# A change to a kernel

A Trainium2 kernel in raw Bass for eight cores. Each change is traced through the code before it is run; then its result is given, and at the end why.

## The inputs

From the reference program:

~~~python
D_MODEL = 1024
BATCH = 8
SEQ = 2048
DEPTH = 4
N_META = 16
EXPAND = 2
D_INNER = EXPAND * D_MODEL
POOL_WINDOWS = (2, 4, 8, 16)
N_POOL_GROUPS = len(POOL_WINDOWS)
POOL_GROUP = D_INNER // N_POOL_GROUPS
GLA_HEADS = 4
GLA_DK_TOTAL = D_INNER // 2
GLA_DK = GLA_DK_TOTAL // GLA_HEADS
GLA_DV = D_INNER // GLA_HEADS
GATE_RANK = 16
GATE_TAU = 16.0
CHUNK = 64
EPS = 1e-6
N_POOL_LAYERS = (DEPTH + 1) // 2
N_GLA_LAYERS = DEPTH // 2
GLA_IN = 2 * GLA_DK_TOTAL + 2 * D_INNER + GATE_RANK
kernel_name = "hybrid_pool_gla_meta_trunk"
def setup_inputs(seed: int = 0) -> dict:
    key = jax.random.key(seed)
    ks = jax.random.split(key, 16)
    f32 = jnp.float32
    nrm = lambda k, shape, s: jax.random.normal(k, shape, f32) * s
    return {
        "x": nrm(ks[0], (BATCH, SEQ, D_MODEL), 1.0),
        "meta": nrm(ks[1], (N_META, D_MODEL), 1.0),
        "final_norm": 1.0 + nrm(ks[2], (D_MODEL,), 0.02),
        "pool_norm": 1.0 + nrm(ks[3], (N_POOL_LAYERS, D_MODEL), 0.02),
        "pool_w_in": nrm(ks[4], (N_POOL_LAYERS, D_MODEL, 2 * D_INNER), D_MODEL ** -0.5),
        "pool_w_grp": nrm(ks[5], (N_POOL_LAYERS, N_POOL_GROUPS, POOL_GROUP, POOL_GROUP), POOL_GROUP ** -0.5),
        "pool_scale": 1.0 + nrm(ks[6], (N_POOL_LAYERS, D_INNER), 0.02),
        "pool_w_out": nrm(ks[7], (N_POOL_LAYERS, D_INNER, D_MODEL), D_INNER ** -0.5),
        "gla_norm": 1.0 + nrm(ks[8], (N_GLA_LAYERS, D_MODEL), 0.02),
        "gla_w_in": nrm(ks[9], (N_GLA_LAYERS, D_MODEL, GLA_IN), D_MODEL ** -0.5),
        "gla_w_gate2": nrm(ks[10], (N_GLA_LAYERS, GATE_RANK, GLA_DK_TOTAL), GATE_RANK ** -0.5),
        "gla_b_gate": nrm(ks[11], (N_GLA_LAYERS, GLA_DK_TOTAL), 0.1),
        "gla_head_norm": 1.0 + nrm(ks[12], (N_GLA_LAYERS, D_INNER), 0.02),
        "gla_w_out": nrm(ks[13], (N_GLA_LAYERS, D_INNER, D_MODEL), D_INNER ** -0.5),
    }
~~~

## The kernel

This version passes the check below. Parts that the changes do not touch are left out, as marked.

~~~python
from contextlib import ExitStack
import numpy as np
import concourse.bass as bass
import concourse.mybir as mybir
from concourse.bass_utils import run_bass_kernel_spmd
F32 = mybir.dt.float32
BF16 = mybir.dt.bfloat16
AF = mybir.ActivationFunctionType
ALU = mybir.AluOpType
D = 1024
SEQ = 2048
NMETA = 16
L = SEQ + NMETA
# ... lines 14 to 17 left out
GROUPS = ((0, 3, 2, 1), (1, 3, 2, 0))
OPEN = 3
BLOCKS = [(0, 144)] + [(144 + 256 * k, 256) for k in range(7)] + [(1936, 128)]
NB = len(BLOCKS)
CHUNKS = [[(0, 16), (16, 128)]] + [[(0, 128), (128, 128)]] * 7 + [[(0, 128)]]
FIRST = [0] + [2 * b for b in range(1, NB)]
T = [(li, g, b) for li in range(4) for g in range(4) for b in range(NB)]
NT = len(T)
# ... lines 26 to 29 left out
    def up(self, key, by=1):
        self.n += by
        assert key not in self.val and (self.seen is None or self.seen[key] == self.n)
        self.val[key] = self.n
        return self.sem, by
    def at(self, key):
        return self.sem, (1 if self.seen is None else self.seen[key])
def is_pool(t):
    return 0 <= t < NT and T[t][0] % 2 == 0
# ... lines 39 to 48 left out
OUT_AT = {}
for _t in range(NT):
    OUT_AT.setdefault(_t + lag(_t), []).append(_t)
def norm_of(t, d):
    for u in (t - d, t - d - 1):
        if 0 <= u < NT and T[u][1] == 3 and lag(u) == t - d - u + 1:
            return T[u][0] + 1, T[u][2]
    return None
# ... lines 57 to 65 stand in the diff
def folds(t, half):
    if not 0 <= t < NT:
        return None
    li, g, b = T[t]
    ui = 4 * li + g + 1
# ... lines 71 to 76 left out
    li, g, b = T[t]
    ui = 4 * li + g + 1
# ... lines 79 to 89 left out
def host_consts():
    c = np.zeros((128, 512), np.float32)
    c[:, 0:128] = c[:, 128:256] = np.triu(np.ones((128, 128), np.float32))
    inv = np.ones((4, 16), np.float32)
    for g, w in enumerate(WINS):
        for t in range(16):
            inv[g, t] = float(w) / min(t + 1, w)
    c[:, 256:320] = inv.reshape(1, 64)
    c[:, 320:336] = (np.arange(128)[:, None] % 32 <= np.arange(16)[None, :])
    return c
def program(nc, seen):
# ... lines 101 to 106 stand in the diff
    wg2p = dt("wg2p", [2, 128, 1024])
    cst = dt("cst", [128, 512])
    out = nc.dram_tensor("out", [128, 8 * SEQ], F32, kind="ExternalOutput").ap()
    es = ExitStack()
# ... lines 111 to 117 stand in the diff
    tri4 = sb("tri4", [128, 16], BF16)
    seg = sb("seg", [128, 512], BF16)
    ones = sb("ones", [128, 128], BF16)
    invw = sb("invw", [128, 64], F32)
    vec = sb("vec", [128, 80], F32)
    nbias = sb("nbias", [128, 16], F32)
    gT = sb("gT", [128, 40], F32)
    epsc = sb("epsc", [128, 1], F32)
# ... lines 126 to 134 stand in the diff
    base = nc.sbuf_base - ARENA
    over = lambda name, lo, dtype, shape: nc.alloc_sbuf_tensor_at(name, shape, dtype, offset=base + lo)
# ... lines 137 to 159 left out
    PS = [E(nc.psum_tensor("ps%d" % i, [128, 512], F32)) for i in range(8)]
    SIG = {}
    def signal(name):
        SIG[name] = Signal(E(nc.semaphore(name)), None if seen is None else seen[name])
        return SIG[name]
    consts_set, consts_in, seg_set, wglr_in = [signal(k) for k in ("consts_set", "consts_in", "seg_set", "wglr_in")]
    x_in = [signal("x_in%d" % b) for b in range(NB)]
    stored = [signal("stored%d" % b) for b in range(NB)]
# ... lines 168 to 170 left out
    z_full, u_full, out_full, fold_full, stat_full, rank_full = [signal(k) for k in ("z_full", "u_full", "out_full", "fold_full", "stat_full", "rank_full")]
    gate_full, k_full, q_full, v_full, att_full, core_full, kv_full, row_full = [
        signal(k) for k in ("gate_full", "k_full", "q_full", "v_full", "att_full", "core_full", "kv_full", "row_full")]
    sig_step, u_out, fold_out, sq_done, sqh_done, rstd_step, rank_out = [
        signal(k) for k in ("sig_step", "u_out", "fold_out", "sq_done", "sqh_done", "rstd_step", "rank_out")]
    gate_exp, gate_ln, ek_done, eq_done, v_out, sb_done, o2_done, rs_step = [
        signal(k) for k in ("gate_exp", "gate_ln", "ek_done", "eq_done", "v_out", "sb_done", "o2_done", "rs_step")]
    y_gated, f_step, added, hn_done, sz_gated, am_done, k_done, q_done, s_done, yt_done, scan_done = [
        signal(k) for k in ("y_gated", "f_step", "added", "hn_done", "sz_gated", "am_done", "k_done", "q_done", "s_done", "yt_done", "scan_done")]
    halo, chain, sums, sql_done, os_step, y_scaled, el_done = [
        signal(k) for k in ("halo", "chain", "sums", "sql_done", "os_step", "y_scaled", "el_done")]
# ... lines 182 to 194 stand in the diff
    def lo_of(t):
        return NMETA if T[t][0] == 3 and T[t][2] == 0 else 0
# ... lines 197 to 220 left out
    def out_bank(now, gg):
        if is_pool(now):
            return 4 + (4 * now + gg) % 3
        if now >= NT:
            return (6, 2, 4, 3)[gg]
        if T[now][2] == NB - 1:
            return (4, 6, 7, 2)[gg]
        return ((6, 2, 7, 4) if summed(now) or scaled(now) or T[now][1] == 3 else (6, 7, 4, 2))[gg]
    def k_bank(t):
# ... lines 230 to 237 stand in the diff
            for s, key in left[b]:
                h.wait_ge(*s.at(key))
            left[b] = list(drained)
            return PS[b]
        def z(t, halves=(0, 1)):
            li, g, b = T[t]
            ui, s = 4 * li + g, g % 2
            c0, n = BLOCKS[b]
            pool = li % 2 == 0
            if by_token(t):
# ... lines 248 to 254 stand in the diff
                    ins.then_inc(*z_full.up((t, c)))
                return
            for k in halves:
                if b == 0:
# ... lines 259 to 265 stand in the diff
                    for kc in range(8):
                        w = (Wt[s][1][:, :].rearrange("p (k kc n) -> p k kc n", k=2, kc=8)[:, k, kc, f * 128:(f + 1) * 128] if pool else
                             Wt[s][2][:, :].rearrange("p (kc n) -> p kc n", kc=8)[:, kc, (2 * k + f) * 128:(2 * k + f + 1) * 128])
                        ins = h.matmul(pz[:, f, :], lhsT=w, rhs=hnT[:, kc, c0:c0 + n], start=kc == 0, stop=kc == 7)
                ins.then_inc(*z_full.up((t, k)))
        def u(t):
            li, g, b = T[t]
            ui, s = 4 * li + g, g % 2
            c0, n = BLOCKS[b]
            Wc = Wt[s][0][:, :].rearrange("p (kc n) -> p kc n", kc=8)
            for k in range(2):
# ... lines 277 to 283 stand in the diff
                    for kc in range(8):
                        ins = h.matmul(pu[:, f, :], lhsT=Wc[:, kc, (2 * k + f) * 128:(2 * k + f + 1) * 128], rhs=hnT[:, kc, c0:c0 + n],
                                       start=kc == 0, stop=kc == 7)
                ins.then_inc(*u_full.up((t, k)))
        def outp(t, now):
            li, g, b = T[t]
            ui, s = 4 * li + g, g % 2
            n, lo = BLOCKS[b][1], lo_of(t)
            w = n - lo
            Wo = Wt[s][2 if li % 2 == 0 else 3][:, :].rearrange("p (oc n) -> p oc n", oc=4)
            if b == 0:
                for q in range(4):
                    h.wait_ge(*(w_in[s][2][q].at((ui, "o")) if li % 2 == 0 else wo_scaled.at((ui, q))))
            if by_token(t):
                for landed in outputs_in(t):
# ... lines 299 to 307 stand in the diff
                        ins = h.matmul(po[:, f, :], lhsT=Wo[:, kc, (2 * gg + f) * 128:(2 * gg + f + 1) * 128], rhs=Y[t % 3][:, kc, lo:n],
                                       start=kc == 0, stop=kc == 3)
                ins.then_inc(*out_full.up((t, gg)))
        def fold(ui, mt, p):
# ... lines 312 to 314 left out
            if mt == 0:
                for q in ((2, 3) if ui == 0 else (0, 1)):
                    h.wait_ge(*w_in[1 if ui == 0 else s][2][q].at((ui, "g")))
            if mt % 4 == 0:
                for q in range(2):
                    h.wait_ge(*w_in[s][3][mt // 2 + q].at((ui, "u")))
            bank(p, (fold_out, (ui, mt)))
            for fc in range(4):
# ... lines 323 to 339 stand in the diff
                    ins = h.matmul(PS[p][32 * q:32 * q + 32, 0:n], lhsT=Wglr[:, 2 * q + e_, :], rhs=hnT[:, 2 * q + e_, c0:c0 + n], start=e_ == 0, stop=e_ == 1)
            ins.then_inc(*rank_full.up(lb))
        def gates(t):
            li, g, b = T[t]
            c0, n = BLOCKS[b]
# ... lines 345 to 350 left out
            for dc in range(2):
                ins = h.matmul(pg[:, dc, :], lhsT=wg2[:, (g % 2) * 256 + dc * 128:(g % 2) * 256 + (dc + 1) * 128], rhs=glrT[:, c0:c0 + n], start=True, stop=True)
            ins.then_inc(*gate_full.up(t))
        def qk(t, which):
            li, g, b = T[t]
            ui, s = 4 * li + g, g % 2
            c0, n = BLOCKS[b]
            i = GW[which]
            Wm = Wt[s][0][:, 2048 * i:2048 * i + 2048].rearrange("p (kc n) -> p kc n", kc=8)
            if b == 0:
# ... lines 361 to 367 stand in the diff
            for dc in range(2):
                for kc in range(8):
                    ins = h.matmul(pq[:, dc, :], lhsT=Wm[:, kc, dc * 128:(dc + 1) * 128], rhs=hnT[:, kc, c0:c0 + n], start=kc == 0, stop=kc == 7)
            ins.then_inc(*(k_full if which == "k" else q_full).up(t))
        def v(t, c):
            li, g, b = T[t]
            ui, s = 4 * li + g, g % 2
            c0 = BLOCKS[b][0] + CHUNKS[b][c][0]
# ... lines 376 to 409 left out
        def core(t, c):
# ... lines 411 to 427 left out
            for ec in range(4):
                ins = h.matmul(po[:, ec, :], lhsT=vb[gc % 3][:, ec * 128:(ec + 1) * 128], rhs=am[par][:, o:o + m], start=True, stop=first)
                if not first:
                    for dc in range(2):
                        ins = h.matmul(po[:, ec, :], lhsT=Sb[(gc + 1) % 2][dc][:, ec * 128:(ec + 1) * 128], rhs=qe[par][:, dc, o:o + m], start=False, stop=dc == 1)
            ins.then_inc(*core_full.up((t, c)))
        def rows(t):
            n, lo = BLOCKS[T[t][2]][1], lo_of(t)
            h.wait_ge(*os_step.at((t, len(CHUNKS[T[t][2]]) - 1, 1)))
            bank(5, (rs_step, (t, 0)))
            h.matmul(PS[5][:, lo:n], lhsT=ones[:], rhs=os_[:, lo:n], start=True, stop=True).then_inc(*row_full.up(t))
        h.wait_ge(*consts_set.at("ones"))
        for _ in range(72):
            h.matmul(PS[0][:, 0:128], lhsT=ones[:], rhs=ones[:], start=True, stop=True)
# ... lines 442 to 458 stand in the diff
            if is_pool(t):
                if rb:
                    rank(rb, 3)
# ... lines 462 to 469 stand in the diff
                    outp(t0, t)
# ... lines 471 to 516 left out
    def scalar(h):
# ... lines 518 to 541 left out
        def u_evict(t, k):
# ... lines 543 to 552 left out
            for f in range(2):
                h.activation(out=U[t % 2][:, 2 * k + f, 16:16 + n], in_=pu[:, f, :], func=AF.Copy,
                             scale=pscale(li // 2, GROUPS[li // 2][g] * 4 + 2 * k + f)).then_inc(*u_out.up((t, 2 * k + f)))
        def fold_evict(ui, mt, p):
            h.wait_ge(*fold_full.at((ui, mt)))
# ... lines 558 to 582 stand in the diff
            h.activation(out=r, in_=r, func=AF.Exp, scale=-0.5).then_inc(*rstd_step.up(lb + (1,)))
        def rank_evict(lb, p):
            c0, n = BLOCKS[lb[1]]
            h.wait_ge(*rank_full.at(lb))
            h.activation(out=glrT[:, c0:c0 + n], in_=PS[p][:, 0:n], func=AF.Copy).then_inc(*rank_out.up(lb))
# ... lines 588 to 637 left out
        def row_a(t):
            n, lo = BLOCKS[T[t][2]][1], lo_of(t)
            h.wait_ge(*row_full.at(t))
            h.activation(out=rs[:, lo:n], in_=PS[5][:, lo:n], func=AF.Ln, scale=1.0 / 512, bias=epsc[:, 0:1]).then_inc(*rs_step.up((t, 0)))
        def row_b(t):
            n, lo = BLOCKS[T[t][2]][1], lo_of(t)
            h.wait_ge(*rs_step.at((t, 0)))
            h.activation(out=rs[:, lo:n], in_=rs[:, lo:n], func=AF.Exp, scale=-0.5).then_inc(*rs_step.up((t, 1)))
        squares((0, 0))
# ... lines 647 to 684 stand in the diff
                gates1(t + 1)
            if is_pool(t):
# ... lines 687 to 689 left out
                    rank_evict(rb, 3)
# ... lines 691 to 698 stand in the diff
                if is_gla(t + 1):
# ... lines 700 to 740 left out
    def vector(h):
        def gate_y(t, k):
# ... lines 743 to 749 stand in the diff
            n, w = BLOCKS[b][1], win(t)
# ... lines 751 to 753 left out
            if w == 2:
                h.wait_ge(*y_gated.at((t, 1)))
                h.scalar_tensor_tensor(out=y, in0=F[:, :, 16:16 + n], scalar=0.5, in1=y, op0=ALU.mult, op1=ALU.mult).then_inc(*f_step.up((t, "y")))
                return
            if b == 0:
# ... lines 759 to 762 left out
                h.tensor_tensor(out=F[:, :, 16:32], in0=F[:, :, 16:32], in1=iw, op=ALU.mult).then_inc(*f_step.up((t, "first")))
                h.wait_ge(*f_step.at((t, "first")))
            h.scalar_tensor_tensor(out=F[:, :, 16:16 + n], in0=F[:, :, 16:16 + n], scalar=1.0 / w, in1=U[t % 2][:, :, 16:16 + n],
                                   op0=ALU.mult, op1=ALU.subtract).then_inc(*f_step.up((t, "f")))
# ... lines 767 to 790 stand in the diff
            h.wait_ge(*gate_ln.at(t))
            if t == 9 * 4:
                h.wait_ge(*seg_set.at(0))
            if is_gla(t - 1):
                h.wait_ge(*el_done.at((t - 1, len(CHUNKS[T[t - 1][2]]) - 1)))
                h.wait_ge(*q_done.at(t - 1))
            if n == 256:
                h.tensor_tensor_scan(out=Eq[:, :, :].rearrange("p a b -> p (a b)"), data0=seg[:, :], data1=la[:, :, :].rearrange("p a b -> p (a b)"),
                                     initial=0.0, op0=ALU.mult, op1=ALU.add).then_inc(*scan_done.up(t))
# ... lines 800 to 804 left out
        def gate_sz(t, k):
# ... lines 806 to 809 left out
            if by_token(t):
# ... lines 811 to 814 left out
                h.tensor_tensor(out=zt[k][:, :], in0=PS[k][:, :], in1=s, op=ALU.mult).then_inc(*sz_gated.up((t, k)))
# ... lines 816 to 822 stand in the diff
            n = BLOCKS[b][1]
# ... lines 824 to 874 left out
        def gate_out(t, c):
# ... lines 876 to 878 left out
            if by_token(t):
                h.wait_ge(*rt_step.at((t, c, 1)))
                h.wait_ge(*sz_gated.at((t, c)))
                h.scalar_tensor_tensor(out=yT[c][:, :], in0=PS[5][:, :], scalar=rt[:, c:c + 1], in1=zt[c][:, :],
                                       op0=ALU.mult, op1=ALU.mult).then_inc(*yt_done.up((t, c)))
# ... lines 884 to 889 left out
                    h.wait_ge(*landed)
# ... lines 891 to 925 stand in the diff
            if early and not (is_pool(t) and lb):
                mean(t - 1)
            if is_pool(t):
                if lb:
                    normalize(lb, range(8))
# ... lines 931 to 946 stand in the diff
                    scale_k(t + 1)
                    scale_q(t + 1)
# ... lines 949 to 965 stand in the diff
                for t0, gg in adds[1:]:
                    add(t0, gg, out_bank(t, gg))
                if len(CHUNKS[T[t][2]]) > 1:
                    state(t, 1)
                if is_gla(t + 1) and T[t][2] < NB - 1:
# ... lines 971 to 991 stand in the diff
        return {2: "d" if T[t][2] else "d0", 4: 1, 8: 2, 16: 3}[win(t)]
    def chain_out(t):
# ... lines 994 to 996 left out
        if w == 8:
# ... lines 998 to 1017 stand in the diff
            p, col = (POOL_PART if (ui // 4) % 2 == 0 else GLA_PART)[what]
            h.dma_start(out=Wt[s][p][:, 1024 * q:1024 * q + 1024],
                        in_=wpack[ui][:, col + 1024 * q:col + 1024 * q + 1024]).then_inc(*w_in[s][p][q].up((ui, what), 16))
# ... lines 1021 to 1094 left out
        def row_sums(t, c):
# ... lines 1096 to 1101 left out
            h.tensor_tensor(out=o2s[:, :, 0:m], in0=o2[:, 0:2, 0:m], in1=o2[:, 2:4, 0:m], op=ALU.add).then_inc(*os_step.up((t, c, 0)))
            h.wait_ge(*os_step.at((t, c, 0)))
            h.tensor_tensor(out=os_[:, o:o + m], in0=o2s[:, 0, 0:m], in1=o2s[:, 1, 0:m], op=ALU.add).then_inc(*os_step.up((t, c, 1)))
# ... lines 1105 to 1111 stand in the diff
        for q in range(2):
            h.dma_start(out=Wt[1][2][:, 2048 + 1024 * q:3072 + 1024 * q], in_=wpack[0][:, 1024 * q:1024 * q + 1024]).then_inc(*w_in[1][2][2 + q].up((0, "g"), 16))
        wload(0, "u", 0)
        wload(0, "u", 1)
        h.dma_start(out=hS[:, 8 * 144:8 * 400], in_=x[:, 8 * 144:8 * 400]).then_inc(*x_in[1].up(0, 16))
# ... lines 1117 to 1127 left out
        h.memset(seg[:, :].rearrange("p (s m) -> p s m", s=4)[:, :, 0:1], 0.0).then_inc(*seg_set.up(0))
        for t in range(OPEN):
# ... lines 1130 to 1140 stand in the diff
            if is_gla(t) and T[t][2] == 0:
                if t == 9 * 4:
                    h.wait_ge(*vec_in.at(0))
# ... lines 1144 to 1158 stand in the diff
                    split_low(h, lb)
                state(t, 0)
# ... lines 1161 to 1164 left out
                if sq:
                    norm_sums(h, sq)
                if len(CHUNKS[T[t][2]]) > 1:
# ... lines 1168 to 1175 stand in the diff
                    if li == 0:
                        h.dma_start(out=tri[:], in_=cst[:, 0:256]).then_inc(*tri_in.up(0, 16))
                        h.dma_start(out=tri4[:], in_=cst[:, 320:336]).then_inc(*tri4_in.up(0, 16))
                    else:
                        h.wait_ge(*gate_full.at(9 * 8 - 1))
                    h.dma_start(out=Wglr[:, :, :], in_=wglrp[li // 2].rearrange("p (kc n) -> p kc n", kc=8)).then_inc(*wglr_in.up(li // 2, 16))
                    for k in range(2):
                        h.dma_start(out=wg2[:, k * 256:(k + 1) * 256], in_=wg2p[li // 2][:, k * 256:(k + 1) * 256]).then_inc(*wg2_in[k].up((li + 1, k), 16))
                if li % 2 == 1 and g < 2 and b == 7:
# ... lines 1185 to 1199 stand in the diff
                h.wait_ge(*k_done.at(tk))
                if is_gla(tk - 2):
                    pb = T[tk - 2][2]
                    h.wait_ge(*kv_full.at((tk - 2, 1, 1) if pb < NB - 1 else (tk - 3, 1, 1)))
                for dc in range(2):
                    if b == 0:
                        for i in range(2):
                            h.dma_start_transpose(out=kd[par][:, dc, i:i + 1, :], in_=keys_of(tk, dc, i)).then_inc(*kd_in[par][dc][i].up(tk, 16))
# ... lines 1208 to 1227 stand in the diff
        pe(h)
# ... lines 1229 to 1248 left out
def prep_inputs(x, meta, final_norm, pool_norm, pool_w_in, pool_w_grp, pool_scale, pool_w_out,
# ... lines 1250 to 1255 left out
    for li in range(4):
# ... lines 1257 to 1280 left out
    for j in range(2):
# ... lines 1282 to 1284 left out
        wglrp[j, :, :, 0:16] = gla_w_in[j][:, 6144:6160].reshape(8, 128, 16).transpose(1, 0, 2)
        for q in range(4):
# ... lines 1287 to 1306 stand in the diff
                             gla_norm, gla_w_in, gla_w_gate2, gla_b_gate, gla_head_norm, gla_w_out)
# ... lines 1308 to 1313 left out
~~~

## The check

Each version is built for the chip and then run in the instruction-level simulator with its race detector on. The run must end, and the outputs must be finite and agree with the reference within bounds. A version can fail by a data race, a semaphore race, a deadlock, NaN or inf, wrong values, a read of memory that it has not written, or a refusal by the build. The simulator fills memory that was never written with NaN and refuses most reads of bytes that still belong to an earlier tile.

## Change 1, to the kernel above

~~~diff
--- before.py
+++ after.py
@@ -57,9 +57,18 @@
 def squared(t):
     return (0, t + 2) if OPEN <= t <= NB - 3 else norm_of(t, 2)
 def summed(t):
-    return (0, t + 2) if OPEN <= t <= NB - 3 else norm_of(t, 3)
+    lb = norm_of(t, 3)
+    return lb if lb and lb[1] == 0 else None
 def scaled(t):
-    return (0, t + 1) if OPEN < t <= NB - 2 else norm_of(t, 4)
+    lb = norm_of(t, 4)
+    return lb if lb and lb[1] == 0 else None
+def leveled(t):
+    if OPEN <= t <= NB - 3:
+        return 0, t + 2
+    lb = norm_of(t, 3)
+    return lb if lb and lb[1] > 0 else None
+def pieces(t):
+    return 2 if T[t][2] == NB - 1 else 4
 def ranked(t):
     lb = norm_of(t, 5)
     return lb if lb and lb[0] % 2 == 1 else None
@@ -101,6 +110,7 @@
     dt = lambda name, shape: nc.dram_tensor(name, shape, F32, kind="ExternalInput").ap()
     x = dt("x", [128, 8 * L])
     gainT = dt("gainT", [128, 40])
+    growp = dt("growp", [5, 128, 1024])
     wpack = dt("wpack", [16, 128, 16384])
     vecp = dt("vecp", [128, 80])
     wglrp = dt("wglrp", [2, 128, 8 * 32])
@@ -111,7 +121,8 @@
     E = es.enter_context
     sb = lambda name, shape, dtype: E(nc.sbuf_tensor(name, shape, dtype))
     hS = sb("h", [128, 8 * L], F32)
-    hB = [hS[:, 8 * c0:8 * (c0 + n)].rearrange("p (k n) -> p k n", k=8) for c0, n in BLOCKS]
+    hB = hS[:, 0:8 * 144].rearrange("p (k n) -> p k n", k=8)
+    hR = [hS[:, 8 * 144 + 1024 * i:8 * 144 + 1024 * i + 1024] for i in range(15)]
     hnT = sb("hnT", [128, 8, L], BF16)
     Wt = [[sb("W%d%d" % (s, p), [128, 4096], BF16) for p in range(4)] for s in range(2)]
     tri = sb("tri", [128, 256], BF16)
@@ -126,9 +137,14 @@
     Wglr = sb("Wglr", [128, 8, 32], BF16)
     wg2 = sb("wg2", [128, 512], BF16)
     glrT = sb("glrT", [128, L], BF16)
-    sqA = sb("sqA", [128, 4, 256], F32)
-    sqh = [sb("sqh%d" % i, [128, 256], BF16) for i in range(2)]
-    sql = [sb("sql%d" % i, [128, 256], BF16) for i in range(2)]
+    grow = sb("grow", [128, 1024], F32)
+    hn = [sb("hn%d" % i, [128, 1024], BF16) for i in range(2)]
+    nb_ = nc.sbuf_base - 4096
+    sqA = nc.alloc_sbuf_tensor_at("sqA", [128, 4, 144], F32, offset=nb_)
+    sqh = nc.alloc_sbuf_tensor_at("sqh", [128, 144], BF16, offset=nb_ + 2304)
+    sql = nc.alloc_sbuf_tensor_at("sql", [128, 144], BF16, offset=nb_ + 2592)
+    nsq = sb("nsq", [128, 2], F32)
+    nrt = sb("nrt", [128, 2], F32)
     sg = [sb("sg%d" % i, [128, 2, 256], F32) for i in range(2)]
     Y = [sb("Y%d" % i, [128, 4, 256], BF16) for i in range(3)]
     arena = sb("arena", [128, ARENA // 4], F32)
@@ -182,13 +198,28 @@
     kd_in = [[[signal("kd_in%d%d%d" % (p, dc, i)) for i in range(2)] for dc in range(2)] for p in range(2)]
     y_in = [[signal("y_in%d%d" % (p, c)) for c in range(2)] for p in range(2)]
     wo_scaled, rt_step = [signal(k) for k in ("wo_scaled", "rt_step")]
-    sums_end, sql_end = signal("sums_end"), signal("sql_end")
-    sums_of = lambda lb: sums_end if lb in ((4, 7), (4, 8)) else sums
-    sql_of = lambda lb: sql_end if lb in ((4, 7), (4, 8)) else sql_done
+    nsq_done, nrt_step, hn_row, grow_in = [signal(k) for k in ("nsq_done", "nrt_step", "hn_row", "grow_in")]
+    hn_in = [signal("hn_in%d" % c) for c in range(2)]
     pscale = lambda j, c: vec[:, 16 * j + c:16 * j + c + 1]
     hnorm = lambda j, c: vec[:, 32 + 16 * j + c:32 + 16 * j + c + 1]
     iview = lambda p, n: PS[p][:, 0:2 * n].rearrange("p (f m) -> p f m", f=2)
     wu = lambda s: Wt[s][3][:, :].rearrange("p (q fc n) -> p q fc n", q=2, fc=4)
+    def tiles_in(b):
+        return [(c, hR[2 * (b - 1) + c]) for c in range(len(CHUNKS[b]))]
+    def hn_ready(h, li, b):
+        if b == 0:
+            h.wait_ge(*hn_done.at((li, 0, 7)))
+        else:
+            for c in range(len(CHUNKS[b])):
+                h.wait_ge(*hn_in[c].at((li, b)))
+    def out_end(t):
+        return out_full.at((t, pieces(t) - 1))
+    def hn_prev(li, b, c):
+        if b > 1 and c < len(CHUNKS[b - 1]):
+            return li, b - 1
+        if b > 1:
+            return li, b - 2
+        return (li - 1, 8 - c) if li else None
     def todo(t):
         li, g, b = T[t]
         return [(c, o, m) for c, (o, m) in enumerate(CHUNKS[b]) if not (li == 3 and b == 0 and c == 0)]
@@ -230,8 +261,6 @@
         return 6 if T[t][2] == 0 and is_gla(t - 1) else 0
     def normed_late(t):
         return is_gla(t) and not by_token(t)
-    def stat_bank(lb):
-        return {(4, 6): 0, (4, 7): 1}.get(lb, 7)
     def pe(h):
         left = {b: [] for b in range(8)}
         def bank(b, *drained):
@@ -248,7 +277,7 @@
                 Wz = Wt[s][2][:, :].rearrange("p (kc n) -> p kc n", kc=8)
                 for c, (o, m) in enumerate(CHUNKS[b]):
                     if g == 0:
-                        h.wait_ge(*hn_done.at((li, b, 7)))
+                        hn_ready(h, li, b)
                     bank(c, (sz_gated, (t, c)))
                     for kc in range(8):
                         ins = h.matmul(PS[c][:, :], lhsT=hnT[:, kc, c0 + o:c0 + o + m], rhs=Wz[:, kc, :], start=kc == 0, stop=kc == 7)
@@ -259,7 +288,7 @@
                     for q in ((2 * k, 2 * k + 1) if pool else range(4)):
                         h.wait_ge(*w_in[s][1 if pool else 2][q].at((ui, "z")))
                 if g == 0:
-                    h.wait_ge(*hn_done.at((li, b, 7)))
+                    hn_ready(h, li, b)
                 bank(k, (y_gated, (t, k)) if pool else (sz_gated, (t, k)))
                 pz = iview(k, n)
                 for f in range(2):
@@ -277,7 +306,7 @@
                 if b == 0:
                     h.wait_ge(*fold_out.at((ui, 7)))
                 if g == 0:
-                    h.wait_ge(*hn_done.at((li, b, 7)))
+                    hn_ready(h, li, b)
                 bank(2 + k, (u_out, (t, 2 * k + 1)))
                 pu = iview(2 + k, n)
                 for f in range(2):
@@ -299,9 +328,15 @@
                     h.wait_ge(*landed)
             else:
                 h.wait_ge(*(f_step.at((t, "y")) if li % 2 == 0 else y_scaled.at(t)))
-            for gg in range(4):
+            for gg in range(pieces(t)):
                 p = out_bank(now, gg)
                 bank(p, (added, (t, gg)))
+                if b > 0:
+                    o = CHUNKS[b][gg // 2][0]
+                    for kc in range(4):
+                        ins = h.matmul(PS[p][:, :], lhsT=Y[t % 3][:, kc, o:o + 128], rhs=Wo[:, kc, 512 * (gg % 2):512 * (gg % 2) + 512], start=kc == 0, stop=kc == 3)
+                    ins.then_inc(*out_full.up((t, gg)))
+                    continue
                 po = PS[p][:, 0:2 * w].rearrange("p (f m) -> p f m", f=2)
                 for f in range(2):
                     for kc in range(4):
@@ -323,17 +358,16 @@
                 ins = h.matmul(PS[p][:, :], lhsT=wu(s)[:, mt // 4, fc, (mt % 4) * 128:(mt % 4 + 1) * 128], rhs=wgv[:, fc, :], start=fc == 0, stop=fc == 3)
             ins.then_inc(*fold_full.up((ui, mt)))
         def stat(lb):
-            p = stat_bank(lb)
-            n = BLOCKS[lb[1]][1]
-            h.wait_ge(*sql_of(lb).at(lb))
-            bank(p, (hn_done, lb + (7,)))
-            h.matmul(PS[p][:, 0:n], lhsT=ones[:], rhs=sqh[lb[1] % 2][:, 0:n], start=True, stop=False)
-            h.matmul(PS[p][:, 0:n], lhsT=ones[:], rhs=sql[lb[1] % 2][:, 0:n], start=False, stop=True).then_inc(*stat_full.up(lb))
+            n = BLOCKS[0][1]
+            h.wait_ge(*sql_done.at(lb))
+            bank(7, (hn_done, lb + (7,)))
+            h.matmul(PS[7][:, 0:n], lhsT=ones[:], rhs=sqh[:, 0:n], start=True, stop=False)
+            h.matmul(PS[7][:, 0:n], lhsT=ones[:], rhs=sql[:, 0:n], start=False, stop=True).then_inc(*stat_full.up(lb))
         def rank(lb, p):
             c0, n = BLOCKS[lb[1]]
             if lb[1] == 0:
                 h.wait_ge(*wglr_in.at(lb[0] // 2))
-            h.wait_ge(*hn_done.at(lb + (7,)))
+            hn_ready(h, *lb)
             bank(p, (rank_out, lb))
             for e_ in range(2):
                 for q in range(4):
@@ -361,7 +395,7 @@
                 for q in range(2):
                     h.wait_ge(*w_in[s][0][2 * i + q].at((ui, "k")))
             if g == 0:
-                h.wait_ge(*hn_done.at((li, b, 7)))
+                hn_ready(h, li, b)
             p = k_bank(t) if which == "k" else 1
             bank(p, (k_done if which == "k" else q_done, t))
             pq = iview(p, n)
@@ -442,17 +476,13 @@
         stat((0, 0))
         for mt in range(8):
             fold(0, mt, mt % 4)
-        stat((0, 1))
         u(0)
         u(1)
         z(0)
-        stat((0, 2))
         z(1)
         u(2)
         outp(0, 2)
-        z(2, (0,))
-        stat((0, 3))
-        z(2, (1,))
+        z(2)
         outp(1, 2)
         for t in range(OPEN, NT + FLUSH):
             lb, rb = summed(t), ranked(t)
@@ -462,8 +492,6 @@
                 if folds(t, 0):
                     fold(*folds(t, 0), 3)
                 z(t, (0,))
-                if t == OPEN:
-                    stat((0, OPEN + 1))
                 z(t, (1,))
                 u(t)
                 for t0 in OUT_AT.get(t, []):
@@ -558,25 +586,42 @@
             h.activation(out=Wt[ui % 2][0][:, mt * 512:(mt + 1) * 512], in_=PS[p][:, :], func=AF.Copy).then_inc(*fold_out.up((ui, mt)))
         def squares(lb):
             li, b = lb
-            c0, n = BLOCKS[b]
-            hf = hnT[:, :, c0:c0 + n].bitcast(F32).rearrange("p (k a) m -> p k a m", a=2)
+            if b > 0:
+                for c, tile in tiles_in(b):
+                    if li == 0:
+                        h.wait_ge(*x_in[b].at(0))
+                    else:
+                        h.wait_ge(*added.at((TLAST(li, b), 2 * c + 1)))
+                    if b == 1:
+                        h.wait_ge(*stat_full.at((li, 0)))
+                    elif li < 4:
+                        h.wait_ge(*hn_free(hn_prev(li, b, c), c))
+                    h.activation(out=hn[c][:, :], in_=tile, func=AF.Square, accum_out=nsq[:, c:c + 1]).then_inc(*nsq_done.up(lb + (c,)))
+                m = len(CHUNKS[b])
+                h.wait_ge(*nsq_done.at(lb + (m - 1,)))
+                pb = hn_prev(li, b, 0)
+                if pb:
+                    h.wait_ge(*hn_row.at(pb + (len(CHUNKS[pb[1]]) - 1,)))
+                h.activation(out=nrt[:, 0:m], in_=nsq[:, 0:m], func=AF.Ln, scale=1.0 / D, bias=epsc[:, 0:1]).then_inc(*nrt_step.up(lb + (0,)))
+                h.wait_ge(*nrt_step.at(lb + (0,)))
+                h.activation(out=nrt[:, 0:m], in_=nrt[:, 0:m], func=AF.Exp, scale=-0.5).then_inc(*nrt_step.up(lb + (1,)))
+                return
+            n = BLOCKS[0][1]
+            hf = hnT[:, :, 0:n].bitcast(F32).rearrange("p (k a) m -> p k a m", a=2)
             if li == 0:
-                h.wait_ge(*x_in[b].at(0))
+                h.wait_ge(*x_in[0].at(0))
             else:
-                h.wait_ge(*added.at((TLAST(li, b), 3)))
-            if sq_prev(lb):
-                h.wait_ge(*sql_of(sq_prev(lb)).at(sq_prev(lb)))
-            h.activation(out=sqA[:, :, 0:n], in_=hB[b][:, 0:4, :], func=AF.Square).then_inc(*sq_done.up(lb + (0,)))
-            h.activation(out=hf, in_=hB[b][:, 4:8, :].rearrange("p k (a m) -> p k a m", a=2), func=AF.Square).then_inc(*sq_done.up(lb + (1,)))
+                h.wait_ge(*added.at((TLAST(li, 0), 3)))
+                for c in range(2):
+                    h.wait_ge(*hn_free((li - 1, 8 - c), c))
+            h.activation(out=sqA[:, :, 0:n], in_=hB[:, 0:4, :], func=AF.Square).then_inc(*sq_done.up(lb + (0,)))
+            h.activation(out=hf, in_=hB[:, 4:8, :].rearrange("p k (a m) -> p k a m", a=2), func=AF.Square).then_inc(*sq_done.up(lb + (1,)))
         def high(lb):
-            n = BLOCKS[lb[1]][1]
-            h.wait_ge(*sums_of(lb).at(lb + (2,)))
-            if lb[1] > 1 or lb[0] > 0:
-                pb = (lb[0], lb[1] - 2) if lb[1] > 1 else (lb[0] - 1, 7 + lb[1])
-                h.wait_ge(*stat_full.at(pb if pb[1] % 2 == lb[1] % 2 else (pb[0], 8)))
-            h.activation(out=sqh[lb[1] % 2][:, 0:n], in_=sqA[:, 0, 0:n], func=AF.Copy).then_inc(*sqh_done.up(lb))
+            n = BLOCKS[0][1]
+            h.wait_ge(*sums.at(lb + (2,)))
+            h.activation(out=sqh[:, 0:n], in_=sqA[:, 0, 0:n], func=AF.Copy).then_inc(*sqh_done.up(lb))
         def rstd(lb):
-            r = PS[stat_bank(lb)][:, 0:BLOCKS[lb[1]][1]]
+            r = PS[7][:, 0:BLOCKS[lb[1]][1]]
             h.wait_ge(*stat_full.at(lb))
             h.activation(out=r, in_=r, func=AF.Ln, scale=1.0 / D, bias=epsc[:, 0:1]).then_inc(*rstd_step.up(lb + (0,)))
             h.wait_ge(*rstd_step.at(lb + (0,)))
@@ -647,38 +692,26 @@
         high((0, 0))
         h.wait_ge(*consts_set.at("eps"))
         rstd((0, 0))
-        for mt in range(4):
-            fold_evict(0, mt, mt)
         squares((0, 1))
-        fold_evict(0, 4, 0)
-        fold_evict(0, 5, 1)
-        high((0, 1))
-        fold_evict(0, 6, 2)
-        fold_evict(0, 7, 3)
-        rstd((0, 1))
+        for mt in range(8):
+            fold_evict(0, mt, mt % 4)
+        squares((0, 2))
         u_evict(0, 0)
         u_evict(0, 1)
-        squares((0, 2))
         u_evict(1, 0)
         u_evict(1, 1)
-        high((0, 2))
+        squares((0, 3))
         sig(0, 0)
-        rstd((0, 2))
         sig(0, 1)
         sig(1, 0)
         sig(1, 1)
-        squares((0, 3))
+        squares((0, 4))
         u_evict(2, 0)
         u_evict(2, 1)
-        high((0, 3))
-        rstd((0, 3))
         sig(2, 0)
         sig(2, 1)
-        squares((0, 4))
         for t in range(OPEN, NT + FLUSH):
             sq, lb, nb, rb = squared(t), summed(t), scaled(t), ranked(t)
-            if t == OPEN:
-                high((0, OPEN + 1))
             if nb:
                 rstd(nb)
             if is_gla(t + 1) and not is_gla(t - 1):
@@ -691,8 +724,6 @@
                 if folds(t, 0):
                     fold_evict(*folds(t, 0), 3)
                 sig(t, 0)
-                if t == OPEN:
-                    rstd((0, OPEN + 1))
                 sig(t, 1)
                 if lb:
                     high(lb)
@@ -743,7 +774,7 @@
             n = BLOCKS[T[t][2]][1]
             h.wait_ge(*sig_step.at((t, k, 2)))
             if k == 0 and t > 2:
-                h.wait_ge(*out_full.at((t - 3, 3)))
+                h.wait_ge(*out_end(t - 3))
             h.tensor_tensor(out=Y[t % 3][:, 2 * k:2 * k + 2, 0:n], in0=iview(k, n), in1=sg[k][:, :, 0:n], op=ALU.mult).then_inc(*y_gated.up((t, k)))
         def mean(t):
             li, g, b = T[t]
@@ -767,24 +798,38 @@
             h.wait_ge(*f_step.at((t, "f")))
             h.tensor_tensor(out=y, in0=F[:, :, 16:16 + n], in1=y, op=ALU.mult).then_inc(*f_step.up((t, "y")))
         def add(t, gg, p):
-            n, lo = BLOCKS[T[t][2]][1], lo_of(t)
-            hh = hB[T[t][2]][:, 2 * gg:2 * gg + 2, lo:n]
+            b = T[t][2]
+            if b > 0:
+                hh = hR[2 * (b - 1) + gg // 2][:, 512 * (gg % 2):512 * (gg % 2) + 512]
+                h.wait_ge(*out_full.at((t, gg)))
+                h.tensor_tensor(out=hh, in0=hh, in1=PS[p][:, :], op=ALU.add).then_inc(*added.up((t, gg)))
+                return
+            n, lo = BLOCKS[b][1], lo_of(t)
+            hh = hB[:, 2 * gg:2 * gg + 2, lo:n]
             po = PS[p][:, 0:2 * (n - lo)].rearrange("p (f m) -> p f m", f=2)
             h.wait_ge(*out_full.at((t, gg)))
             h.tensor_tensor(out=hh, in0=hh, in1=po, op=ALU.add).then_inc(*added.up((t, gg)))
         def normalize(lb, kcs):
             li, b = lb
-            c0, n = BLOCKS[b]
+            n = BLOCKS[0][1]
             h.wait_ge(*rstd_step.at(lb + (1,)))
             if lb == (0, 0):
                 h.wait_ge(*consts_in.at(0))
-            a0 = NMETA if li == 4 and b == 0 else 0
+            a0 = NMETA if li == 4 else 0
             for kc in kcs:
-                dst = hnT[:, kc, c0:c0 + n] if li < 4 else hB[b][:, kc, a0:n]
-                h.scalar_tensor_tensor(out=dst, in0=hB[b][:, kc, a0:n], scalar=gT[:, li * 8 + kc:li * 8 + kc + 1], in1=PS[stat_bank(lb)][:, a0:n],
+                dst = hnT[:, kc, 0:n] if li < 4 else hB[:, kc, a0:n]
+                h.scalar_tensor_tensor(out=dst, in0=hB[:, kc, a0:n], scalar=gT[:, li * 8 + kc:li * 8 + kc + 1], in1=PS[7][:, a0:n],
                                        op0=ALU.mult, op1=ALU.mult).then_inc(*hn_done.up(lb + (kc,)))
-        def sums_dve(lb):
-            norm_sums(h, lb)
+        def level(lb, cs=(0, 1)):
+            li, b = lb
+            for c, tile in tiles_in(b):
+                if c not in cs:
+                    continue
+                h.wait_ge(*nrt_step.at(lb + (1,)))
+                if b == 1 and c == 0:
+                    h.wait_ge(*grow_in.at(li))
+                h.scalar_tensor_tensor(out=hn[c][:, :] if li < 4 else tile, in0=tile, scalar=nrt[:, c:c + 1], in1=grow[:, :],
+                                       op0=ALU.mult, op1=ALU.mult).then_inc(*hn_row.up(lb + (c,)))
         def scan(t):
             b = T[t][2]
             n = BLOCKS[b][1]
@@ -816,7 +861,7 @@
                 return
             h.wait_ge(*sig_step.at((t, k, 2)))
             if k == 0:
-                h.wait_ge(*out_full.at((t - 3, 3)))
+                h.wait_ge(*out_end(t - 3))
             h.tensor_tensor(out=Y[t % 3][:, 2 * k:2 * k + 2, 0:n], in0=iview(k, n), in1=sg[k][:, :, 0:n], op=ALU.mult).then_inc(*sz_gated.up((t, k)))
         def mask(t):
             b = T[t][2]
@@ -891,35 +936,29 @@
             h.tensor_tensor(out=yt[:, :, o:o + m], in0=po, in1=Y[t % 3][:, :, o:o + m], op=ALU.mult).then_inc(*yt_done.up((t, c)))
         h.memset(ones[:], 1.0).then_inc(*consts_set.up("ones"))
         h.memset(epsc[:], EPS).then_inc(*consts_set.up("eps"))
-        for b in range(2):
-            sums_dve((0, b))
-            split_low(h, (0, b))
-            normalize((0, b), range(8))
+        norm_sums(h, (0, 0))
+        split_low(h, (0, 0))
+        normalize((0, 0), range(8))
+        level((0, 1))
         h.wait_ge(*vec_in.at(0))
         h.tensor_scalar(out=nbias[:], in0=vec[:, 64:80], scalar1=-1.0, scalar2=None, op0=ALU.mult).then_inc(*nbias_set.up(0))
-        sums_dve((0, 2))
-        split_low(h, (0, 2))
+        level((0, 2))
         gate_y(0, 0)
-        normalize((0, 2), range(4))
         gate_y(0, 1)
-        normalize((0, 2), range(4, 8))
         mean(0)
+        level((0, 3))
         gate_y(1, 0)
         gate_y(1, 1)
-        for gg in range(2):
+        for gg in range(4):
             add(0, gg, out_bank(2, gg))
-        sums_dve((0, 3))
-        for gg in range(2, 4):
-            add(0, gg, out_bank(2, gg))
-        split_low(h, (0, 3))
         mean(1)
+        level((0, 4))
         for gg in range(4):
-            normalize((0, 3), range(2 * gg, 2 * gg + 2))
             add(1, gg, out_bank(2, gg))
         gate_y(2, 0)
         gate_y(2, 1)
         for t in range(OPEN, NT + FLUSH):
-            lb = scaled(t)
+            lb, vb_ = scaled(t), leveled(t)
             if is_gla(t + 1):
                 scan(t + 1)
             early = is_pool(t - 1) and (lag(t - 1) == 1 or is_gla(t))
@@ -931,16 +970,16 @@
                     if early:
                         mean(t - 1)
                 gate_y(t, 0)
-                if t == OPEN:
-                    normalize((0, OPEN + 1), range(4))
+                if vb_:
+                    level(vb_, (0,))
                 gate_y(t, 1)
-                adds = [(t0, gg) for t0 in OUT_AT.get(t, []) for gg in range(4)]
+                if vb_:
+                    level(vb_, (1,))
+                adds = [(t0, gg) for t0 in OUT_AT.get(t, []) for gg in range(pieces(t0))]
                 for i, (t0, gg) in enumerate(adds):
-                    if i == 2 and is_pool(t - 1) and not early:
+                    if i == len(adds) // 2 and is_pool(t - 1) and not early:
                         mean(t - 1)
                     add(t0, gg, out_bank(t, gg))
-                if t == OPEN:
-                    normalize((0, OPEN + 1), range(4, 8))
                 if not adds and is_pool(t - 1) and not early:
                     mean(t - 1)
                 if is_gla(t + 1):
@@ -949,17 +988,21 @@
             elif is_gla(t):
                 if lb:
                     normalize(lb, range(4))
+                if vb_:
+                    level(vb_, (0,))
                 mask(t)
                 gate_sz(t, 0)
                 if lb:
                     normalize(lb, range(4, 8))
+                if vb_:
+                    level(vb_, (1,))
                 gate_sz(t, 1)
                 state(t, 0)
                 if is_gla(t + 1):
                     scale_k(t + 1)
                 if is_gla(t + 1) and T[t][2] == NB - 1:
                     scale_q(t + 1)
-                adds = [(t0, gg) for t0 in OUT_AT.get(t, []) for gg in range(4)]
+                adds = [(t0, gg) for t0 in OUT_AT.get(t, []) for gg in range(pieces(t0))]
                 for t0, gg in adds[:1]:
                     add(t0, gg, out_bank(t, gg))
                 gate_out(t, 0)
@@ -971,21 +1014,16 @@
                     scale_q(t + 1)
                 if len(CHUNKS[T[t][2]]) > 1:
                     gate_out(t, 1)
-            elif t == NT:
-                normalize((4, 5), range(8))
-                for gg in range(4):
-                    add(t - 1, gg, out_bank(t, gg))
-                sums_dve((4, 7))
-                split_low(h, (4, 7))
-                sums_dve((4, 8))
-                normalize((4, 6), range(8))
-                split_low(h, (4, 8))
-                normalize((4, 7), range(8))
-                normalize((4, 8), range(8))
+            elif t >= NT:
+                for t0 in OUT_AT.get(t, []):
+                    for gg in range(pieces(t0)):
+                        add(t0, gg, out_bank(t, gg))
+                if vb_:
+                    level(vb_)
     def TLAST(li, b):
         return 36 * (li - 1) + 27 + b
-    def sq_prev(lb):
-        return (lb[0], lb[1] - 1) if lb[1] else ((lb[0] - 1, NB - 1) if lb[0] else None)
+    def hn_free(lb, c):
+        return hn_in[c].at(lb)
     def o2_prev(t, c):
         return (t, 0) if c and 0 in [i[0] for i in todo(t)] else None
     def last_chain(t):
@@ -998,20 +1036,19 @@
             return SB if T[t][2] % 2 else SA
         return SB
     def norm_sums(h, lb):
-        li, b = lb
-        c0, n = BLOCKS[b]
-        hf = hnT[:, :, c0:c0 + n].bitcast(F32).rearrange("p (k a) m -> p k a m", a=2)
+        n = BLOCKS[0][1]
+        hf = hnT[:, :, 0:n].bitcast(F32).rearrange("p (k a) m -> p k a m", a=2)
         qa = sqA[:, :, 0:n].rearrange("p k (a m) -> p k a m", a=2)
         h.wait_ge(*sq_done.at(lb + (1,)))
-        h.tensor_tensor(out=qa, in0=qa, in1=hf, op=ALU.add).then_inc(*sums_of(lb).up(lb + (0,)))
-        h.wait_ge(*sums_of(lb).at(lb + (0,)))
-        h.tensor_tensor(out=sqA[:, 0:2, 0:n], in0=sqA[:, 0:2, 0:n], in1=sqA[:, 2:4, 0:n], op=ALU.add).then_inc(*sums_of(lb).up(lb + (1,)))
-        h.wait_ge(*sums_of(lb).at(lb + (1,)))
-        h.tensor_tensor(out=sqA[:, 0, 0:n], in0=sqA[:, 0, 0:n], in1=sqA[:, 1, 0:n], op=ALU.add).then_inc(*sums_of(lb).up(lb + (2,)))
+        h.tensor_tensor(out=qa, in0=qa, in1=hf, op=ALU.add).then_inc(*sums.up(lb + (0,)))
+        h.wait_ge(*sums.at(lb + (0,)))
+        h.tensor_tensor(out=sqA[:, 0:2, 0:n], in0=sqA[:, 0:2, 0:n], in1=sqA[:, 2:4, 0:n], op=ALU.add).then_inc(*sums.up(lb + (1,)))
+        h.wait_ge(*sums.at(lb + (1,)))
+        h.tensor_tensor(out=sqA[:, 0, 0:n], in0=sqA[:, 0, 0:n], in1=sqA[:, 1, 0:n], op=ALU.add).then_inc(*sums.up(lb + (2,)))
     def split_low(h, lb):
-        n = BLOCKS[lb[1]][1]
+        n = BLOCKS[0][1]
         h.wait_ge(*sqh_done.at(lb))
-        h.tensor_tensor(out=sql[lb[1] % 2][:, 0:n], in0=sqA[:, 0, 0:n], in1=sqh[lb[1] % 2][:, 0:n], op=ALU.subtract).then_inc(*sql_of(lb).up(lb))
+        h.tensor_tensor(out=sql[:, 0:n], in0=sqA[:, 0, 0:n], in1=sqh[:, 0:n], op=ALU.subtract).then_inc(*sql_done.up(lb))
     def pool(h):
         def wload(ui, what, q):
             s = ui % 2
@@ -1105,7 +1142,7 @@
         def load_weights(t):
             for ui, what, q in loads(t):
                 if ui > 1:
-                    h.wait_ge(*out_full.at((9 * (ui - 2) + NB - 1, 3)))
+                    h.wait_ge(*out_end(9 * (ui - 2) + NB - 1))
                 if what == "o" and (ui // 4) % 2 == 0 or ui == 1 and what == "g":
                     h.wait_ge(*fold_full.at((ui if what == "o" else 0, 7)))
                 wload(ui, what, q)
@@ -1130,11 +1167,9 @@
             load_weights(t)
             halo_copy(t)
             chain_sums(t)
-        norm_sums(h, (0, OPEN + 1))
         for t in range(OPEN, NT + FLUSH):
             sq, lb = squared(t), summed(t)
-            if t == OPEN:
-                split_low(h, (0, OPEN + 1))
+            sq = sq if sq and sq[1] == 0 else None
             if normed_late(t - 1):
                 scale_y(t - 1)
             load_weights(t)
@@ -1144,15 +1179,13 @@
                 for q in range(4):
                     scale_wo(t, q)
             if is_pool(t):
-                if sq and t < NB:
-                    norm_sums(h, sq)
                 halo_copy(t)
                 if is_gla(t + 1):
                     keep_el(t + 1)
                 if lb:
                     split_low(h, lb)
                 chain_sums(t)
-                if sq and t >= NB:
+                if sq:
                     norm_sums(h, sq)
             elif is_gla(t):
                 if lb:
@@ -1168,8 +1201,6 @@
                     state(t, 1)
                 if normed_late(t):
                     row_sums(t, 1)
-            elif t == NT:
-                split_low(h, lb)
             if 0 <= t < NT:
                 li, g, b = T[t]
                 if li % 2 == 0 and (g, b) == (1, 0):
@@ -1185,15 +1216,33 @@
                     h.wait_ge(*gate_full.at(t + 1))
                     h.dma_start(out=wg2[:, g * 256:(g + 1) * 256], in_=wg2p[li // 2][:, (g + 2) * 256:(g + 3) * 256]).then_inc(*wg2_in[g].up((li, g + 2), 16))
     def sync(h):
+        def level_out(lb):
+            li, b = lb
+            for c, tile in tiles_in(b):
+                h.wait_ge(*hn_row.at(lb + (c,)))
+                if li < 4:
+                    c0 = BLOCKS[b][0] + CHUNKS[b][c][0]
+                    h.dma_start_transpose(out=hnT[:, :, c0:c0 + 128], in_=hn[c][:, :]).then_inc(*hn_in[c].up(lb, 16))
+                else:
+                    o0 = 8 * 128 + 1024 * (2 * (b - 1) + c)
+                    h.dma_start(out=out[:, o0:o0 + 1024], in_=tile).then_inc(*stored[b].up(c, 16))
+            if b == NB - 1 and li < 4:
+                h.dma_start(out=grow[:], in_=growp[li + 1]).then_inc(*grow_in.up(li + 1, 16))
         h.dma_start(out=gT[:], in_=gainT[:, :]).then_inc(*consts_in.up(0, 16))
         h.dma_start(out=hS[:, 0:8 * 144], in_=x[:, 0:8 * 144]).then_inc(*x_in[0].up(0, 16))
+        h.dma_start(out=grow[:], in_=growp[0]).then_inc(*grow_in.up(0, 16))
         h.dma_start(out=vec[:], in_=vecp[:, :]).then_inc(*vec_in.up(0, 16))
         h.dma_start(out=invw[:], in_=cst[:, 256:320]).then_inc(*iw_in.up(0, 16))
+        level_out((0, 1))
         for b in range(3, NB):
             c0, n = BLOCKS[b]
             h.wait_ge(*(w_in[0][2][0].at((0, "o")) if b == 3 else w_in[0][2][3].at((0, "o")) if b == 4 else x_in[b - 2].at(0)))
             h.dma_start(out=hS[:, 8 * c0:8 * (c0 + n)], in_=x[:, 8 * c0:8 * (c0 + n)]).then_inc(*x_in[b].up(0, 16))
+            if 4 <= b < 7:
+                level_out((0, b - 2))
         for t in range(NT + FLUSH):
+            if leveled(t):
+                level_out(leveled(t))
             if is_gla(t + 1) and T[t + 1][2] < NB - 1:
                 tk = t + 1
                 par, b = tk % 2, T[tk][2]
@@ -1208,20 +1257,18 @@
                     else:
                         h.dma_start_transpose(out=kd[par][:, dc, :, :], in_=ke[par][:, dc, :]).then_inc(*kd_in[par][dc][0].up(tk, 16))
             if by_token(t):
-                h.wait_ge(*out_full.at((t - 3, 3)))
+                h.wait_ge(*out_end(t - 3))
                 for c, (o, m) in enumerate(CHUNKS[T[t][2]]):
                     h.wait_ge(*yt_done.at((t, c)))
                     h.dma_start_transpose(out=Y[t % 3][:, :, o:o + m], in_=yT[c][:, :]).then_inc(*y_in[t % 2][c].up(t, 16))
             lb = scaled(t)
             if lb and lb[0] == 4:
-                b = lb[1]
-                c0, n = BLOCKS[b]
-                a0 = max(c0, NMETA)
+                n = BLOCKS[0][1]
                 h.wait_ge(*hn_done.at(lb + (7,)))
-                h.dma_start(out=out[:, 8 * (a0 - NMETA):8 * (c0 + n - NMETA)].rearrange("p (k n) -> p k n", k=8),
-                            in_=hB[b][:, :, a0 - c0:n]).then_inc(*stored[b].up(0, 16))
+                h.dma_start(out=out[:, 0:8 * (n - NMETA)].rearrange("p (k n) -> p k n", k=8), in_=hB[:, :, NMETA:n]).then_inc(*stored[0].up(0, 16))
         for b in range(NB):
-            h.wait_ge(*stored[b].at(0))
+            for c in range(len(CHUNKS[b]) if b else 1):
+                h.wait_ge(*stored[b].at(c))
     block = E(nc.Block())
     @block.tensor
     def _(h):
@@ -1287,20 +1334,21 @@
             wg2p[j, 32 * q:32 * q + 16] = gla_w_gate2[j]
     norms = [f(pool_norm)[0], f(gla_norm)[0], f(pool_norm)[1], f(gla_norm)[1], f(final_norm).reshape(-1)]
     gainT = np.concatenate([g.reshape(8, 128).T for g in norms], axis=1)
-    shared = {"gainT": np.ascontiguousarray(gainT), "cst": host_consts(),
+    growp = np.stack([np.broadcast_to(g.reshape(1, 1024), (128, 1024)) for g in norms])
+    shared = {"gainT": np.ascontiguousarray(gainT), "growp": np.ascontiguousarray(growp), "cst": host_consts(),
               "wpack": wp, "vecp": vecp, "wglrp": wglrp.reshape(2, 128, 256), "wg2p": wg2p}
     xs, mt = f(x), f(meta)
     xr = []
     for b in range(xs.shape[0]):
-        full = np.concatenate([mt, xs[b]], axis=0).T.reshape(8, 128, L).transpose(1, 0, 2)
-        xr.append(np.ascontiguousarray(np.concatenate([full[:, :, c0:c0 + n].reshape(128, 8 * n) for c0, n in BLOCKS], axis=1)))
+        full = np.concatenate([mt, xs[b]], axis=0)
+        first = full[0:144].T.reshape(8, 128, 144).transpose(1, 0, 2).reshape(128, 8 * 144)
+        rest = full[144:].reshape(15, 128, 1024).transpose(1, 0, 2).reshape(128, 15 * 1024)
+        xr.append(np.ascontiguousarray(np.concatenate([first, rest], axis=1)))
     return shared, xr
 def tokens_of(o):
-    parts = []
-    for c0, n in BLOCKS:
-        a, b = max(c0, NMETA) - NMETA, c0 + n - NMETA
-        parts.append(o[:, 8 * a:8 * b].reshape(128, 8, b - a))
-    return np.concatenate(parts, axis=2).transpose(2, 1, 0).reshape(SEQ, D)
+    first = o[:, 0:1024].reshape(128, 8, 128).transpose(2, 1, 0).reshape(128, D)
+    rest = o[:, 1024:].reshape(128, 15, 1024).transpose(1, 0, 2).reshape(1920, D)
+    return np.concatenate([first, rest], axis=0)
 def kernel(x, meta, final_norm, pool_norm, pool_w_in, pool_w_grp, pool_scale, pool_w_out,
            gla_norm, gla_w_in, gla_w_gate2, gla_b_gate, gla_head_norm, gla_w_out, _cores=8):
     shared, xr = prep_inputs(x, meta, final_norm, pool_norm, pool_w_in, pool_w_grp, pool_scale, pool_w_out,
~~~

### Trace

1. Hunks in diff order.
 - `summed`, `scaled`: block 0 only. New `leveled`, `pieces`.
 - `growp` input. `hB` covers block 0; `hR` is 15 token-major tiles of [128,1024] fp32.
 - New `grow`, `hn[2]`, `nsq`, `nrt`; `sqA`, `sqh`, `sql` are placed over the last 4096 bytes.
 - Signals `nsq_done`, `nrt_step`, `hn_row`, `grow_in`, `hn_in[c]`; `hn_ready`, `out_end`, `hn_prev`.
 - PE: `hn_ready` waits, token-major `outp`, `stat` on bank 7.
 - Scalar: `squares` with `accum_out`, new opening order.
 - Vector: `add` by tile, `level`, new tail.
 - Pool: norm sums for block 0 only. Sync: `level_out`, `stored[b]` counted per tile.
 - Host: repacked x, output and gains.

2. Space and overlay. Removed: 4096 + 1024 + 1024 = 6144 bytes. Added: 4096 + 4096 + 16. Growth is about 2 KiB; ARENA's value is left out, so no total is formed. The overlay needs 2304 + 288 + 288 = 2880 of the 4096 bytes of `hn0`, `hn1`. It fits.

3. Can `hn` be written while `sql` or `sqA` is still read? For b == 1, `squares` waits `stat_full.at((li, 0))`, which follows the sums, high and low splits. In the other direction, `squares((li,0))` waits `hn_free((li - 1, 8 - c), c)`: tile 0 was last used by block 8 and tile 1 by block 7. CHUNKS[8] has one entry, so those keys exist. For li = 4, `hn` is only the scalar engine's dump, and no later transpose reads it. Ordered.

4. `hn` reuse for li < 4. Block 2 waits `hn_in` of block 1, block 3 of block 2, block 8 (c=0) of block 7. `level` writes `hn[c]` after `nrt_step.at(lb + (1,))`, which follows the scalar's `nsq_done` wait on the last tile; counts are cumulative. `level_out` waits `hn_row`. Each new transpose on `hn_in[c]` is issued after a chain containing the wait on its predecessor, so only one increment per `hn_in[c]` is in flight. Closed by `h.wait_ge(*hn_free(hn_prev(li, b, c), c))`.

5. `nsq` and `nrt`. Ln reads both columns after `nsq_done`; Exp waits `nrt_step` key 0, so Ln has finished before the next Square overwrites `nsq`. The next Ln waits `hn_row` of the previous block's last tile: block 1 of layer li waits (li-1, 8, 0). `nrt` is safe. ACT accepts an accumulator output, and fp32 [P,1] scalars are legal on both engines.

6. `grow`. The load of row li+1 follows `hn_row` (li, 8, 0), the last reader; `level` at b == 1 waits `grow_in.at(li)`. Rows 0 to 4 exist. One load is in flight at a time.

7. Opening order. Scalar `squares((0,1))` needs `stat_full((0,0))`, which PE issues before the folds. `squares((0,2))` needs `hn_in` (0,1); sync issues that before its load loop. `squares((0,3))` needs (0,2), issued at b = 4. `squares((0,4))` needs (0,3), issued at b = 5 after `x_in[3]`. Vector reaches `level((0,3))` after `mean(0)`; the scalar issues `squares((0,3))` before `sig(0, 0)` without needing that level. `level((0,4))` follows `gate_y(1, 1)`, whose `sig` precedes `squares((0,4))`. No cycle. Blocks 5 to 8 follow at t = 3 to 6 through `leveled`.

8. Steady state. At a pool step t the scalar squares block b+1, waiting for `hn_in` of block b, which vector levels at the same t, tile 0 after `gate_y(t, 0)` and tile 1 after `gate_y(t, 1)`. Would squares stand ahead of `sig(t, 0)`? The scalar line calling `squares(sq)` is left out, so this stays unconfirmed; the printed opening of the loop has no such call before `sig`.

9. Output product. For b > 0 lhsT is Y [128,128] and rhs is Wo [128,512], so the output is 512 fp32, exactly one bank. Block 8 has pieces 0 and 1; `out_end` uses key 1 and `squares` waits `added` key 2c+1 = 1. Middle blocks use keys 0 to 3. `hR[2*(b-1)+c]` starts at token 144 + 256(b-1) + 128c, matching host packing. `bank(p, (added, (t, gg)))` guards the reuse.

10. Transposes into `hnT`. The input is bf16 [128,1024], the output [128,8,128]; c0 = 144 gives a byte offset of 288 = 9×32, and 272 gives 544 = 17×32. Printed transposes are all on the sync queue, one stream. Earlier readers in PE are done by the time `added((TLAST(li, b), ...))` holds. `hn_ready` waits both tiles before use.

11. Tail. The earlier sync loop stored all of layer 4 through `scaled`, so it had to reach t = 147; `leveled` for (4,8) needs 146 and is reached. Output offset 1024 + 1024i ends at 16384. Values and bounds hold.

12. `stored[b]`. In `level_out`, for li = 4, block 1: wait `hn_row` (4,1,0); DMA tile 0 with `stored[1].up(0, 16)`; wait `hn_row` (4,1,1); DMA tile 1 with `stored[1].up(1, 16)`. Is the second DMA ordered after the first completes? `hn_row` (4,1,1) comes from vector and waits on `nrt_step`, not on `stored`; nothing between the two DMAs waits `stored`. Both can be in flight on one semaphore.

13. The waits at the end: `for c in range(len(CHUNKS[b]) if b else 1): h.wait_ge(*stored[b].at(c))`. For b = 1 to 7 these are ≥16, then ≥32. The first is keyed to tile 0, but tile 1's increments can fill it. The Trainium skill's DMA page says two DMAs from one queue are not ordered in completion, and that two in flight on one semaphore can pass the lower count before the first has landed; one semaphore per in-flight transfer is needed. Elsewhere in the printed code concurrent transfers get separate signals: `hn_in[c]`, `y_in[..][c]`, `kd_in[..][dc][i]`, `w_in[..][q]`. The final ≥32 makes the data land before the end, so values are unharmed, yet the ≥16 wait can be met by different increments.

14. Ranking. No data race, bad operand or wrong value appears in the printed lines; the squares position in step 8 is only a hidden risk. A `stored[b]` wait at 16 with two unordered DMA increments exists on every schedule as an ordering gap. The forecast is a semaphore race at the final waits, late in an otherwise sound run.

Verdict before the run: it fails with a semaphore race (chance of passing: 33 in 100).

### Result

The version failed with a semaphore race.

~~~text
SemaphoreRace: SP (I-30031) waits for semaphore $119 stored6 >= 16, which can be met by SP (I-30011) (incremented it to 16) and also by SP (I-30013) (incremented it to 32): on hardware the wait may pass after either.
~~~

## Trying a fix

Steps 12 and 13 found it: I-30011 and I-30013 are the two tile stores of block 6, and I-30031 is the wait for `stored6` at 16. The repair must wait only for the total, 32 for two tiles, which needs both increments and no order between them.

~~~diff
--- before.py
+++ after.py
@@ -1268,6 +1268,5 @@
                 h.dma_start(out=out[:, 0:8 * (n - NMETA)].rearrange("p (k n) -> p k n", k=8), in_=hB[:, :, NMETA:n]).then_inc(*stored[0].up(0, 16))
         for b in range(NB):
-            for c in range(len(CHUNKS[b]) if b else 1):
-                h.wait_ge(*stored[b].at(c))
+            h.wait_ge(*stored[b].at(len(CHUNKS[b]) - 1 if b else 0))
     block = E(nc.Block())
     @block.tensor
~~~

Each final wait now asks for everything its semaphore receives: 32 for blocks 1 to 7, 16 for blocks 0 and 8. No later increment exists that could stand in, and key 0 or 1 exists in every case. No buffer or instruction other than the waits changes. The reported wait stands near the end of the sync program, so little remains unseen; the main risk is a later mismatch in the output values. Chance of passing: 94 in 100.

The patched version passed the check.

The patched version passed, so the ambiguity of the waits that the patch changes was the only fault the check had left to report; it was not run on a chip. The program ends after the same counts as before, so the patch only quiets the check and gives up no overlap. "The repair must wait only for the total" is too strong: a `stored` semaphore per tile, as `hn_in[c]` has, would also do.

## Why change 1 failed

The rule that decides is the message's: where the waiting engine does not already know the DMAs complete, an increment that a wait does not count must be ordered after the wait, or after the increments that the wait counts. The second store's increment in block 6 is ordered after neither. The Trainium skill's DMA page supports it, since two DMAs in flight on a shared semaphore can pass a lower count before the first has landed.

Before the change each block had one store, so 16 was the total.

The failing version waited for 32 directly after 16, with nothing between, so an early pass let nothing through. A chip would not be harmed by this wait; only the checker objects.

The trace in hindsight. The forecast was right. Step 12 found the two stores with no wait on `stored` between them, and step 13 the ambiguous final wait. Step 13 also saw that the wait for 32 leaves values unharmed. Its "one semaphore per in-flight transfer is needed" is too strong: the patched version keeps both stores on one semaphore, which is sound where the only wait is for the total.

Step 11 takes a lag of 1 without saying so when it writes that `leveled` for (4,8) "needs 146 and is reached". With `TLAST(4, 8)` = 143 and `lag(u) == t - d - u + 1`, t is 145 plus the lag, and `lag` is left out. The removed lines `elif t == NT:` and `add(t - 1, gg, out_bank(t, gg))` add the output of tile 143 at t = 144, which fits a lag of 1. "had to reach t = 147" rests on the same lag. Whatever the lag, `leveled` comes one step before the earlier `scaled`, so "is reached" stands.

Step 8 rested on left-out lines for the place of `squares(sq)`; step 2 formed no total without ARENA. The patched version leaves both places as they were, so in the simulator neither was a fault.

To carry over. When a change splits one store into several DMAs on one semaphore, check every wait for a count below the total: unless each later DMA is issued only after that wait, or after the DMAs that it counts have completed, the wait can be ambiguous, as here, and the full total is the safe count. A wait between the DMAs on some other event gives that order if the event comes after a chain containing a wait on the earlier DMA; the one on `hn_row` between the two tiles here does not.
